# Mean-of-squares matmul for the differential-attention sub-norm in `mix_out`, moved from one fp32 product to a high/low F32R pair in borrowed buffers

A Trainium2 kernel in raw Bass, reviewed for correctness before it was run.

## The reference

~~~python
import math
import jax, jax.numpy as jnp
from jax import lax
import numpy as np
D_MODEL = 1024
BATCH = 1
SEQ = 2048
DEPTH = 1
CHUNK = 64
N_META = 16
Q_BLOCK = 128
MIX_WIDTH = D_MODEL
EPS = 1e-6
NEG = -1e30
DA_HEADS = 4
DA_WIDTH = MIX_WIDTH // 2
DA_V_DIM = DA_WIDTH // DA_HEADS
DA_HEAD_DIM = DA_V_DIM // 2
DA_QK = DA_HEADS * 2 * DA_HEAD_DIM
MLA_HEADS = 4
MLA_WIDTH = MIX_WIDTH - DA_WIDTH
MLA_V = MLA_WIDTH // MLA_HEADS
MLA_NOPE = 128
MLA_ROPE = 64
MLA_Q_RANK = D_MODEL // 4
MLA_KV_RANK = D_MODEL // 8
ROPE_THETA = 10000.0
IN_SIZES = (DA_QK, DA_QK, DA_WIDTH, MLA_Q_RANK, MLA_KV_RANK, MLA_ROPE)
IN_WIDTH = sum(IN_SIZES)
IN_SPLITS = tuple(int(s) for s in np.cumsum(IN_SIZES)[:-1])
D_FF = 4 * D_MODEL
kernel_name = "hymba_diffattn_mla_sandwich_block"
def _rms(x, g):
    xf = x.astype(jnp.float32)
    y = xf * lax.rsqrt(jnp.mean(xf * xf, axis=-1, keepdims=True) + EPS)
    return (y * g.astype(jnp.float32)).astype(x.dtype)
def _chunk_ids(pos):
    return jnp.where(pos < N_META, 0, (pos - N_META) // CHUNK + 1)
def _chunk_mask(qpos, kpos):
    return _chunk_ids(kpos)[None, :] <= _chunk_ids(qpos)[:, None]
def _sweep_query_blocks(fn, qs, L):
    n_blk = -(-L // Q_BLOCK)
    Lp = n_blk * Q_BLOCK
    def prep(q):
        b, h, _, d = q.shape
        q = jnp.pad(q, ((0, 0), (0, 0), (0, Lp - L), (0, 0)))
        return jnp.moveaxis(q.reshape(b, h, n_blk, Q_BLOCK, d), 2, 0)
    qpos = jnp.arange(Lp, dtype=jnp.int32).reshape(n_blk, Q_BLOCK)
    out = lax.map(lambda a: fn(a[0], *a[1]), (qpos, tuple(prep(q) for q in qs)))
    nb, b, h, qb, dv = out.shape
    out = jnp.moveaxis(out, 0, 2).reshape(b, h, Lp, dv)
    return out[:, :, :L]
def _rope_tables(L):
    inv_freq = 1.0 / (ROPE_THETA ** (jnp.arange(0, MLA_ROPE, 2, dtype=jnp.float32) / MLA_ROPE))
    ang = jnp.arange(L, dtype=jnp.float32)[:, None] * inv_freq[None, :]
    return jnp.cos(ang), jnp.sin(ang)
def _rope(x, cos, sin):
    half = x.shape[-1] // 2
    x1, x2 = x[..., :half], x[..., half:]
    c = cos.astype(x.dtype)
    s = sin.astype(x.dtype)
    return jnp.concatenate([x1 * c - x2 * s, x2 * c + x1 * s], axis=-1)
def _diff_attention(q, k, v, lq1, lk1, lq2, lk2, g_sub, lambda_init):
    B, L, _ = q.shape
    q = q.reshape(B, L, DA_HEADS, 2, DA_HEAD_DIM).transpose(0, 2, 1, 3, 4)
    k = k.reshape(B, L, DA_HEADS, 2, DA_HEAD_DIM).transpose(0, 2, 1, 3, 4)
    q1, q2 = q[..., 0, :], q[..., 1, :]
    k1, k2 = k[..., 0, :], k[..., 1, :]
    v = v.reshape(B, L, DA_HEADS, DA_V_DIM).transpose(0, 2, 1, 3)
    f32 = jnp.float32
    lam = (jnp.exp(jnp.sum(lq1.astype(f32) * lk1.astype(f32)))
           - jnp.exp(jnp.sum(lq2.astype(f32) * lk2.astype(f32))) + lambda_init)
    slopes = 2.0 ** (-8.0 * jnp.arange(1, DA_HEADS + 1, dtype=f32) / DA_HEADS)
    scale = DA_HEAD_DIM ** -0.5
    kpos = jnp.arange(L, dtype=jnp.int32)
    def blk(qp, q1b, q2b):
        mask = _chunk_mask(qp, kpos)
        dist = jnp.abs(qp[:, None] - kpos[None, :]).astype(f32)
        bias = jnp.where(mask[None], -slopes[:, None, None] * dist[None], NEG)
        s1 = jnp.einsum('bhqd,bhkd->bhqk', q1b, k1).astype(f32) * scale + bias
        s2 = jnp.einsum('bhqd,bhkd->bhqk', q2b, k2).astype(f32) * scale + bias
        a = jax.nn.softmax(s1, axis=-1) - lam * jax.nn.softmax(s2, axis=-1)
        return jnp.einsum('bhqk,bhkv->bhqv', a.astype(v.dtype), v)
    o = _sweep_query_blocks(blk, (q1, q2), L)
    o = _rms(o, g_sub) * (1.0 - lambda_init)
    return o.transpose(0, 2, 1, 3).reshape(B, L, DA_WIDTH)
def _mla(cq, ckv, kr, g_q, w_q_up, g_kv, w_kv_up, cos, sin):
    B, L, _ = cq.shape
    q = (_rms(cq, g_q) @ w_q_up).reshape(B, L, MLA_HEADS, MLA_NOPE + MLA_ROPE)
    q_nope = q[..., :MLA_NOPE]
    q_rope = _rope(q[..., MLA_NOPE:], cos[:, None, :], sin[:, None, :])
    kv = (_rms(ckv, g_kv) @ w_kv_up).reshape(B, L, MLA_HEADS, MLA_NOPE + MLA_V)
    k_nope, v = kv[..., :MLA_NOPE], kv[..., MLA_NOPE:]
    k_rope = _rope(kr, cos, sin)
    q = jnp.concatenate([q_nope, q_rope], axis=-1).transpose(0, 2, 1, 3)
    k = jnp.concatenate(
        [k_nope, jnp.broadcast_to(k_rope[:, :, None, :], (B, L, MLA_HEADS, MLA_ROPE))],
        axis=-1).transpose(0, 2, 1, 3)
    v = v.transpose(0, 2, 1, 3)
    scale = (MLA_NOPE + MLA_ROPE) ** -0.5
    kpos = jnp.arange(L, dtype=jnp.int32)
    def blk(qp, qb):
        bias = jnp.where(_chunk_mask(qp, kpos), 0.0, NEG).astype(jnp.float32)
        s = jnp.einsum('bhqd,bhkd->bhqk', qb, k).astype(jnp.float32) * scale + bias
        p = jax.nn.softmax(s, axis=-1)
        return jnp.einsum('bhqk,bhkv->bhqv', p.astype(v.dtype), v)
    o = _sweep_query_blocks(blk, (q,), L)
    return o.transpose(0, 2, 1, 3).reshape(B, L, MLA_WIDTH)
def setup_inputs(seed: int = 0) -> dict:
    key = jax.random.key(seed)
    ks = jax.random.split(key, 24)
    f32 = jnp.float32
    def nrm(k, shape, scale):
        return jax.random.normal(k, shape, f32) * scale
    def gain(k, shape):
        return 1.0 + 0.02 * jax.random.normal(k, shape, f32)
    return {
        "x": nrm(ks[0], (BATCH, SEQ, D_MODEL), 1.0),
        "meta_tokens": nrm(ks[1], (N_META, D_MODEL), 1.0),
        "g_attn_pre": gain(ks[2], (DEPTH, D_MODEL)),
        "w_in": nrm(ks[3], (DEPTH, D_MODEL, IN_WIDTH), D_MODEL ** -0.5),
        "da_lambda_q1": nrm(ks[4], (DEPTH, DA_HEAD_DIM), 0.1),
        "da_lambda_k1": nrm(ks[5], (DEPTH, DA_HEAD_DIM), 0.1),
        "da_lambda_q2": nrm(ks[6], (DEPTH, DA_HEAD_DIM), 0.1),
        "da_lambda_k2": nrm(ks[7], (DEPTH, DA_HEAD_DIM), 0.1),
        "g_da_sub": gain(ks[8], (DEPTH, DA_V_DIM)),
        "g_mla_q": gain(ks[9], (DEPTH, MLA_Q_RANK)),
        "w_mla_q_up": nrm(ks[10], (DEPTH, MLA_Q_RANK, MLA_HEADS * (MLA_NOPE + MLA_ROPE)), MLA_Q_RANK ** -0.5),
        "g_mla_kv": gain(ks[11], (DEPTH, MLA_KV_RANK)),
        "w_mla_kv_up": nrm(ks[12], (DEPTH, MLA_KV_RANK, MLA_HEADS * (MLA_NOPE + MLA_V)), MLA_KV_RANK ** -0.5),
        "w_o": nrm(ks[13], (DEPTH, MIX_WIDTH, D_MODEL), MIX_WIDTH ** -0.5),
        "g_attn_post": gain(ks[14], (DEPTH, D_MODEL)),
        "g_mlp_pre": gain(ks[15], (DEPTH, D_MODEL)),
        "w_ff1": nrm(ks[16], (DEPTH, D_MODEL, D_FF), D_MODEL ** -0.5),
        "w_ff2": nrm(ks[17], (DEPTH, D_FF, D_MODEL), D_FF ** -0.5),
        "g_mlp_post": gain(ks[18], (DEPTH, D_MODEL)),
    }
def reference(x, meta_tokens, g_attn_pre, w_in, da_lambda_q1, da_lambda_k1, da_lambda_q2,
              da_lambda_k2, g_da_sub, g_mla_q, w_mla_q_up, g_mla_kv, w_mla_kv_up, w_o,
              g_attn_post, g_mlp_pre, w_ff1, w_ff2, g_mlp_post):
    B = x.shape[0]
    meta = jnp.broadcast_to(meta_tokens.astype(x.dtype)[None], (B, N_META, D_MODEL))
    h = jnp.concatenate([meta, x], axis=1)
    L = h.shape[1]
    cos, sin = _rope_tables(L)
    for l in range(DEPTH):
        lambda_init = 0.8 - 0.6 * math.exp(-0.3 * l)
        u = _rms(h, g_attn_pre[l])
        proj = u @ w_in[l]
        q_da, k_da, v_da, cq, ckv, kr = jnp.split(proj, IN_SPLITS, axis=-1)
        y_da = _diff_attention(q_da, k_da, v_da, da_lambda_q1[l], da_lambda_k1[l],
                               da_lambda_q2[l], da_lambda_k2[l], g_da_sub[l], lambda_init)
        y_mla = _mla(cq, ckv, kr, g_mla_q[l], w_mla_q_up[l], g_mla_kv[l], w_mla_kv_up[l], cos, sin)
        mix = jnp.concatenate([y_da, y_mla], axis=-1) @ w_o[l]
        h = h + _rms(mix, g_attn_post[l])
        u = _rms(h, g_mlp_pre[l])
        f = jnp.square(jax.nn.relu(u @ w_ff1[l])) @ w_ff2[l]
        h = h + _rms(f, g_mlp_post[l])
    return h[:, N_META:]
_drawn_inputs = setup_inputs
def setup_inputs(seed=0):
    import zlib
    import numpy as np
    out = dict(_drawn_inputs(seed))
    spreads = {}
    factors = {'g_da_sub': 26.389,
     'g_mla_q': 8.0,
     'g_mla_kv': 8.0,
     'g_attn_post': 10.396,
     'g_mlp_pre': 38.593,
     'g_mlp_post': 62.882,
     'da_lambda_k1': 4.626,
     'da_lambda_q2': 4.882}
    for name, (base, spread) in spreads.items():
        noise = np.random.default_rng([zlib.crc32(name.encode()), seed]).standard_normal(out[name].shape)
        drawn = base * np.exp(spread * noise) if base else spread * noise
        out[name] = __import__('jax').numpy.asarray(drawn.astype(out[name].dtype))
    for name, factor in factors.items():
        out[name] = (out[name] * factor).astype(out[name].dtype)
    return out
~~~

## The kernel before

This version passed the check below.

Parts that the change does not touch are left out, as marked.

~~~python
import math
from contextlib import ExitStack
import numpy as np
import concourse.bass as bass
from concourse import mybir
F32 = mybir.dt.float32
F32R = mybir.dt.float32r
ALU = mybir.AluOpType
ACT = mybir.ActivationFunctionType
AX = mybir.AxisListType
P = 128
D = 1024
SEQ = 2048
META = 16
L = SEQ + META
CHUNK = 64
NT = SEQ // P
KD = D // P
EPS = 1e-6
NEG = -1e30
LOWEST = -3.0e38
DA_H, DA_HD, DA_V = 4, 64, 128
MLA_H, NOPE, ROPE, MLA_V = 4, 128, 64, 128
QR, KVR = 256, 128
DFF = 4096
DA_W = DA_H * DA_V
C_Q, C_KV, C_R = 3 * DA_W, 3 * DA_W + QR, 3 * DA_W + QR + KVR
IN_W = C_R + ROPE
LAMBDA_INIT = 0.8 - 0.6 * math.exp(-0.0)
DA_SCALE = DA_HD ** -0.5
MLA_SCALE = (NOPE + ROPE) ** -0.5
TOK_CHUNKS = [(0, META)] + [(META + 512 * i, 512) for i in range(SEQ // 512)]
LP = 2176
U0 = LP - L
R0, RP = 16, 2080
EVEN_CHUNKS = [(0, META + 3 * P)] + [(META + P * t, P * n) for t, n in ((3, 4), (7, 3), (10, 3), (13, 3))]
TILES = [(0, META)] + [(META + P * i, P) for i in range(NT)]
# ... lines 38 to 45 left out
def aligned(nc, ctx, name, shape, dt=F32, side="left"):
    n = math.prod(shape[1:])
    tile = ctx.enter_context(nc.sbuf_tensor(name, [shape[0], n + -n % (P if n >= P else 32)], dt, side=side))[:, 0:n]
    names = ["a", "b", "c", "d"][:len(shape) - 1]
    return tile if len(names) == 1 else tile.rearrange(f"p ({' '.join(names)}) -> p {' '.join(names)}", **dict(zip(names, shape[1:])))
class Memory:
# ... lines 52 to 58 left out
    def ps(self, name, cols=512):
        return self.ctx.enter_context(self.nc.psum_tensor(name, [P, cols], F32))
    def sem(self, name):
        self.sems.append(self.nc.alloc_semaphore(name))
# ... lines 63 to 91 left out
def in_proj(nc, io, scr, u_hi, u_lo, ident, g_col, eps, cv_w, up, shared):
    NM, NQ, FIRST, STEP = 2 * DA_W // P, len(EVEN_CHUNKS), 2, 2
    EARLY = [(q, m) for q in range(NQ) for m in range(FIRST)]
    SLOT = [0, 0, 1, 1, 2, 3, 4, 2, 3, 4]
    AHEAD, SEEN = 6, [sum(c0 < e0 + n for c0, _ in TILES) for e0, n in EVEN_CHUNKS]
    w_hi, w_lo, o_hi, o_lo, stored = shared.w_hi, shared.w_lo, shared.o_hi, shared.o_lo, shared.stored
    with ExitStack() as ctx:
        mem = Memory(nc, ctx, io.used)
        NX = 4
# ... lines 101 to 357 left out
CV_W = 512
CV_FIRST = (0, 2, 3, 1)
CV_C = QR + KVR + ROPE
CV_COLS = [[(0, C_Q, CV_C)], [(0, 2 * DA_W, DA_W)]]
def cv_proj(nc, io, scr, u_hi, u_lo, ident, g_col, eps, cv_w, up, shared, ahead):
    W = CV_W
    NP = 4
    with ExitStack() as ctx:
# ... lines 366 to 389 left out
        N = len(TILES)
        KP = KD // NP
# ... lines 392 to 580 left out
NQF, NR = MLA_H * NOPE, MLA_H * ROPE
WQ = NQF + 2 * NR
UP_Q_LOADS = 4 * (QR // P) + 1
# ... lines 584 to 607 left out
def load_up_weights(sp, io, up, at):
    HALF = ROPE // 2
# ... lines 610 to 626 left out
def mla_up(nc, io, scr, ident, up, ahead, shared):
    KQ = QR // P
    NPC = SEQ // 512
    with ExitStack() as ctx:
        mem = Memory(nc, ctx, io.used)
        NS = UP_OUTS
# ... lines 633 to 647 left out
        NB = 8
# ... lines 649 to 656 left out
        TURN_K, TURN_V = 0, 1 + KQ
# ... lines 658 to 662 left out
        WO_AT = {jobs.index(("rope", piece, 0)): piece - 2 for piece in (2, 3)}
        LAST = 4
# ... lines 665 to 833 left out
UP_OUTS = 8
# ... lines 835 to 851 left out
KEY_PIECES = [(0, GROUP0_W)] + [(GROUP0_W + 512 * q, 512) for q in range(NT // 4 - 1)]
AHEAD_WORDS = LP + 4 * 512 + 4 * DA_HD
def tiles_ahead(nc, mem, ctx, wide):
    ahead = Arrays()
    sb = lambda name, shape, dt: aligned(nc, ctx, f"ahead_{name}", shape, dt)
# ... lines 857 to 874 left out
def load_first_keys(sp, scr, ahead, g):
    c0, n = KEY_PIECES[g]
    cols = slice(c0, c0 + n)
    for j, src in enumerate((scr.qk_hi, scr.qk_lo)):
        for half in range(2):
            sp.dma_start(f32(ahead.keys[half * 64:half * 64 + 64, j::2, cols]),
                         by_component(src, DA_H, cols)).then_inc(ahead.start_loaded[g], 16)
def load_first_head(sp, io, scr, ahead, g):
    load_first_keys(sp, scr, ahead, g)
# ... lines 884 to 905 left out
def attention(nc, io, scr, ident, ahead, latent):
    H = DA_H
    COMPS = 2
    NG = NT // 4
    scale = DA_SCALE
    with ExitStack() as ctx:
# ... lines 912 to 919 left out
        NPT = 8
        NTB = 3
# ... lines 922 to 929 left out
        NSB = 4
# ... lines 931 to 948 left out
        LATE = len(late.jobs)
        chunks = [(i, c, k0, n) for i in range(NT) for c in range(COMPS) for k0, n in row_chunks(i)]
        NCH = len(chunks)
        tiles_of = lambda g: 1 + 4 * (g + 1)
        NKT = sum(tiles_of(g) for g in range(NG))
        kt_base = [sum(tiles_of(a) for a in range(g)) for g in range(NG)]
        KEY_LOADS = 4
        START_LOADS = 1 + KEY_LOADS
        Q_LOADS = 2
# ... lines 958 to 1025 left out
        PHASES = (((0, 1), ((1, 3),), 0.2, 7), ((2,), ((0, 0), (0, 1)), 0.15, 7), ((3,), ((0, 2),), 0.2, 7))
        SCALE_AFTER, END_AFTER = 2, 5
        STEPS = head_steps()
# ... lines 1029 to 1051 left out
        LATE_AT = {max(3, 2 * j + 4): j for j in range(LATE)}
        LATE_COPY_AT = {n + 2: j for n, j in LATE_AT.items()}
        stage = Programs()
        @stage.sync
        def _(sp):
            def load_keys(h, u):
                for j, src in enumerate((scr.qk_hi, scr.qk_lo)):
                    for half in range(2):
                        sp.dma_start(f32(keys[u][half * 64:half * 64 + 64, j::2, :]),
                                     by_component(src, h + DA_H, slice(0, L))).then_inc(keys_loaded[u], 16)
            def load_bias(h, u):
                sp.dma_start(bias[u][:, :], flat(io.bias[ds(h, 1), :, :])).then_inc(bias_loaded[u], 16)
            def load_latent():
                for j, src in enumerate((scr.c_hi, scr.c_lo)):
                    sp.dma_start(f32(ahead.keys[:, 2 * j:2 * j + 2, :]), src[:, 2:4, :]).then_inc(ahead.latent_loaded, 16)
                sp.dma_start(ahead.bias[:, :], io.bias[DA_H, :, :]).then_inc(ahead.latent_loaded, 16)
            def load_v(h, g):
                cols = ds(h * P, P)
# ... lines 1070 to 1240 left out
        def _(pe):
# ... lines 1242 to 1272 left out
            def turn(h, g, t, u, **at):
                if t == 0:
                    pe.wait_ge(probs_ready, NT * h + 4 * g + 4)
                    if isinstance(h, int) and (h, g) == (0, 0):
                        pe.wait_ge(late_copied, LATE)
                        pe.wait_ge(ahead.ropes_added, MLA_H // 2 * (SEQ // 512))
                n, (k0, rows_of) = kt_base[g] + t, key_cols(t)
                if n >= NTB:
# ... lines 1281 to 1302 left out
class MixStart:
    W_AHEAD = 4
    def __init__(self, nc, mem, ctx, wide, latent):
# ... lines 1306 to 1320 left out
        with ExitStack() as place:
            place.enter_context(nc.psum_tensor("mix_ps_filler", [P, D], F32))
            self.ps_m0 = place.enter_context(nc.psum_tensor("ff_ps_m0", [P, D], F32))
# ... lines 1324 to 1327 left out
def load_mix_w(sp, scr, work, mix, k):
    sp.wait_ge(mix.w_lo_ready, k - 3)
    sp.dma_start(work[:, k % 4], scr.w_vo[k - DA_H]).then_inc(mix.w_loaded[k % 4], 16)
def load_mix_y(sp, scr, mix, t, u):
    sp.dma_start(mix.y[:, u], scr.yT[:, :, ds(t * P, P)].rearrange("f p t -> p f t")).then_inc(mix.y_loaded[u], 16)
def latent_attention(nc, io, scr, ident, work, ahead, mix):
    H = MLA_H
    NG = NT // 4
    scale = MLA_SCALE
    with ExitStack() as ctx:
# ... lines 1338 to 1345 left out
        NPT = 8
        NTB = 3
# ... lines 1348 to 1357 left out
        NSB = 4
# ... lines 1359 to 1374 left out
        NCH = len(chunks)
        tiles_of = lambda g: 1 + 4 * (g + 1)
        NKT = sum(tiles_of(g) for g in range(NG))
        kt_base = [sum(tiles_of(a) for a in range(g)) for g in range(NG)]
        Q_LOADS = 3
# ... lines 1380 to 1403 left out
        SPLITS = {first_chunk(0): [("split_q", 0, 1)], first_chunk(6): [("split_q", 0, 2)],
# ... lines 1405 to 1440 left out
        PHASES = (((0, 1), ((1, 3),), 0.2, 7), ((2,), ((0, 0), (0, 1)), 0.15, 7), ((3,), ((0, 2),), 0.2, 7))
        SCALE_AFTER = 2
        STEPS = head_steps()
# ... lines 1444 to 1466 left out
        def _(sp):
            def load_q(h, pair, u, g):
                load_latent_q(sp, scr, ahead, h, pair, u, g)
            def store(h, g):
                sp.wait_ge(o_copied, NG * h + g + 1)
                sp.dma_start(flat(scr.yT[ds(h + DA_H, 1), :, 512 * g:512 * g + 512]), o_out[:, g % 2]).then_inc(o_stored[g % 2], 16)
            def q_read(h, g):
                sp.wait_ge(q_split, 2 * (NG * h + g) + 2)
# ... lines 1475 to 1497 left out
            for sem in ahead.o_stored:
                sp.wait_ge(sem, 16 * 2 * DA_H)
            head(0, 0, 0)
            with sp.Fori(0, H // 2 - 1) as j:
# ... lines 1502 to 1514 left out
        def _(pool):
# ... lines 1516 to 1519 left out
            pool.wait_ge(scores_read, NCH * H)
            pool.memset(eps[:, :], EPS).then_inc(const_set, 1)
            pool.memset(ones, 1.0 / DA_V).then_inc(const_set, 1)
            pool.wait_ge(w_o_loaded, 32)
            pool.tensor_scalar(g_sub[:, 1:2], g_sub[:, 0:1], 1.0 - LAMBDA_INIT, 1.0, ALU.mult, ALU.mult).then_inc(gain_made, 1)
            pool.wait_ge(gain_made, 1)
            for k in range(DA_H):
                pool.tensor_scalar(work[:, k], work[:, k], g_sub[:, 1:2], 1.0, ALU.mult, ALU.mult).then_inc(mix.w_gained, 1)
        @stage.scalar
        def _(act):
# ... lines 1530 to 1541 left out
            def out(h, g, **at):
                act.wait_ge(pv_done, NKT * h + kt_base[g] + tiles_of(g))
                if first_head(h) and g < 2:
                    act.wait_ge(ahead.o_stored[g], 16 * 2 * DA_H)
                else:
                    act.wait_ge(o_stored[g % 2], 16 * (2 * h + g // 2))
# ... lines 1548 to 1568 left out
            def last_high(h, g, t, **at):
                high(h, g, t, **at)
                if t == 2:
                    act.wait_ge(scores_ready, NCH * H)
                    act.wait_ge(const_set, 2)
                    act.wait_ge(mix.y_loaded[0], 16)
                    act.activation(sq.rearrange("p (f t) -> p f t", f=DA_H), mix.y[:, 0, 0:DA_H], ACT.Square).then_inc(mix.sq_ready, 1)
                if t == 6:
                    act.wait_ge(mix.mean_ready, 1)
                    act.activation(y_rstd, ps_s[0][:, :], ACT.Ln, bias=eps[:, :]).then_inc(mix.log_ready, 1)
                    act.wait_ge(mix.log_ready, 1)
# ... lines 1580 to 1588 left out
        def _(dve):
# ... lines 1590 to 1640 left out
            def last_low(h, g, t, **at):
                low(h, g, t, **at)
                if t == 7:
                    dve.wait_ge(mix.rstd_ready, 1)
                    dve.tensor_tensor(mix.y[:, 0, 0:DA_H], mix.y[:, 0, 0:DA_H], y_rstd.rearrange("p (f t) -> p f t", f=DA_H),
                                      ALU.mult).then_inc(mix.normed, 1)
                if t == 10:
# ... lines 1648 to 1654 left out
        def _(pe):
# ... lines 1656 to 1698 left out
            def last_turn(h, g, t, u, **at):
                turn(h, g, t, u, **at)
                if t == 4:
                    pe.wait_ge(mix.sq_ready, 1)
                    pe.wait_ge(scores_read, NCH * H)
                    pe.matmul(ps_s[0][:, :], ones, sq, start=True, stop=True).then_inc(mix.mean_ready, 1)
            heads(pe, {"chunk": scores, "turn": turn, "product": product}, {"turn": last_turn})
            pe.wait_ge(mix.y_lo_ready, 1)
# ... lines 1707 to 1710 left out
GROUPS = (16, 16, 8, 8, 8, 8)
FF1_GROUPS = 2
KH = KD // 2
KINDS = ("p1", "p5", "p6", "p3", "p7", "p2", "p4")
SUMS = {"p5": 0, "p6": 1, "p7": 2, "p4": 3}
PIECES = ("c11", "c12", "c21", "c22")
# ... lines 1717 to 1730 left out
class Ring:
    JOBS = {2: 1, 6: 2, 10: 3, 19: 4, 23: 5}
# ... lines 1733 to 1763 left out
def store_sum(sp, scr, ring, g, kind):
    i, slot = {"p5": (0, 0), "p7": (1, 1), "p6": (2, 2), "p4": (3, 0)}[kind]
    sp.wait_ge(ring.t_made, ring.sums_before(g) + 1 + i)
    sp.dma_start(scr.t[g, SUMS[kind]], ring.tile[slot][:, :, :]).then_inc(ring.t_stored, 16)
# ... lines 1768 to 1805 left out
class First:
    def __init__(self, nc, mem, mix):
        self.mv_hi, self.mv_lo, self.st_hi, self.st_lo = {}, {}, {}, {}
        for k in KINDS[:2]:
            self.mv_hi[k], self.mv_lo[k] = (mem.sb(f"ff_mv_{s}_{k}", [P, KH, 512], F32R) for s in ("hi", "lo"))
            self.st_hi[k], self.st_lo[k] = (mem.sb(f"ff_st_{s}_{k}", [P, KH, P], F32R) for s in ("hi", "lo"))
        self.mv_hi_ready, self.mv_lo_ready, self.st_hi_ready, self.st_lo_ready, self.sum_made, self.product_done = (
            mem.sem(f"ff_{s}") for s in ("mv_hi_ready", "mv_lo_ready", "st_hi_ready", "st_lo_ready", "sum_made", "product_done"))
        self.s1_taken, self.s5_taken = (mem.sem(f"ff_{s}_taken") for s in ("s1", "s5"))
        self.pieces = mem.sb("ff_pieces", [P, 8 * 512])
        self.h_stored, self.u_stored = ([mem.sem(f"ff_{s}_stored{u}") for u in range(2)] for s in ("h", "u"))
        self.ps_x = mem.ps("ff_ps_x0")
        self.ps_r = mem.ps("ff_ps_r")
        mem.ps("ff_ps_m0_place", D)
        self.ps_m = [mix.ps_m0, mem.ps("ff_ps_m1", D)]
    def more_stationary(self, nc, ctx):
        for k in KINDS[2:4]:
            self.st_hi[k], self.st_lo[k] = (aligned(nc, ctx, f"ff_st_{s}_{k}", [P, KH, P], F32R) for s in ("hi", "lo"))
        self.s1, self.s5 = (aligned(nc, ctx, f"ff_{s}", [P, 512]) for s in ("s1", "s5"))
    def more_moving(self, wide):
        for i, k in enumerate(KINDS[2:4]):
            self.mv_hi[k], self.mv_lo[k] = (wide[:, 2 * i + j, 0:4 * 512].rearrange("p (k n) -> p k n", k=KH) for j in range(2))
    def sums(self):
        return {"p5": self.ps_r[:, :], "p6": self.ps_m[0][:, 512:D], "p7": self.ps_m[1][:, 0:512], "p3": self.ps_m[1][:, 512:D]}
    def wait_stored(self, engine, *which):
        for sems in which:
            for sem in sems:
                engine.wait_ge(sem, 16 * NT // 2)
def mix_out(nc, io, scr, work, ident, edge, ring, raw, early, mix):
    with ExitStack() as ctx:
        mem = Memory(nc, ctx, io.used)
        xres, hn = work[:, 0:2], work[:, 2:4]
        w_hi, w_lo = (had + [rest[:, k] for k in range(KD - len(had))] for had, rest in
                      ((had, mem.sb(f"mo_w_{s}", [P, KD - len(had), D], F32R)) for s, had in (("hi", mix.w_hi), ("lo", mix.w_lo))))
        ones = mix.v_raw[:, 2 * KD]
        g_post = mix.o_out[:, :, :].rearrange("p a n -> p (a n)")
        y = mix.y
        y_hi, y_lo = [mix.y_hi, mix.y_hi_second], [mix.y_lo, mem.sb("mo_y_lo", [P, KD, P], F32R)[:, :, :]]
        sq = y_rstd = early.pieces[:, 3 * D:3 * D + DA_H * P]
        h = early.pieces[:, 0:2 * D].rearrange("p (u n) -> p u n", u=2)
        eps = mem.sb("mo_eps", [P, 1])
        g_pre = edge[:, KD:2 * KD]
        u_out = early.pieces[:, 2 * D:3 * D].rearrange("p (k t) -> p k t", k=KD)
        stat = mem.sb("mo_stat", [P, 2, 6])
        ps_r, ps_m = early.ps_r, early.ps_m
        ps_t = mem.ps("mo_ps_t", D)
        const_loaded, const_set = mem.sem("mo_const_loaded"), mem.sem("mo_const_set")
        w_loaded, w_hi_ready, w_lo_ready, y_loaded = mix.w_loaded, mix.w_hi_ready, mix.w_lo_ready, mix.y_loaded
        x_loaded = [mem.sem(f"mo_x_loaded{u}") for u in range(2)]
        sq_ready, mean_ready, y_log_ready, y_rstd_ready, y_normed = mix.sq_ready, mix.mean_ready, mix.log_ready, mix.rstd_ready, mix.normed
        y_hi_ready, y_lo_ready, mix_ready = mix.y_hi_ready, mix.y_lo_ready, mem.sem("mo_mix_ready")
        stat_step = mem.sem("mo_stat_step")
        post_ready, h_ready, hn_ready, hT_ready = (mem.sem(f"mo_{s}_ready") for s in ("post", "h", "hn", "hT"))
        u_ready = mem.sem("mo_u_ready")
        h_stored, u_stored = early.h_stored, early.u_stored
        sums = {k: bank.rearrange("p (k c) -> p k c", k=KH) for k, bank in early.sums().items()}
        def steps(engine, body):
            for s in range(4):
                body(s, s % 2, s // 2, s >= 1, s >= 2, True)
            with engine.Fori(2, FIRST_SUM // 2) as j:
                for u in range(2):
                    body(2 * j + u, u, j, True, True, False)
            for s in range(FIRST_SUM - 1, NT + 2):
                body(s, s % 2, s // 2, s < NT, True, False)
        FIRST_SUM = 9
        QUARTER_AT = (FIRST_SUM, FIRST_SUM + 2, FIRST_SUM + 3)
        QUARTER_TILES = {FIRST_SUM: NT // 4, FIRST_SUM + 2: NT // 2, FIRST_SUM + 3: NT // 2}
        SUM_AT = (FIRST_SUM + 3, FIRST_SUM + 4, FIRST_SUM + 4, FIRST_SUM + 6)
# ... lines 1874 to 1882 left out
        def _(sp):
# ... lines 1884 to 1895 left out
            for n in range(2):
                load_stationary(sp, io, scr, raw, n)
            def body(s, u, nth, prep, post, first):
                if not post:
                    return
                if prep:
                    hold(sp, y_lo_ready, s - 1)
                    load_mix_y(sp, scr, mix, s, u)
                if isinstance(s, int) and s == FIRST_SUM + 4:
                    store_sum(sp, scr, ring, 0, "p5")
                if isinstance(s, int) and s == FIRST_SUM + 5:
                    sp.wait_ge(ring.t_made, 3)
# ... lines 1908 to 1917 left out
                sp.dma_start(io.out[0, cols, :], h[:, u]).then_inc(h_stored[u], 16)
                if prep:
                    load_x(s, u)
                if isinstance(s, int) and s in QUARTER_AT:
# ... lines 1922 to 1935 left out
        def _(pool):
            pool.memset(ones[:, :], 1.0 / DA_V).then_inc(const_set, 1)
            pool.memset(eps[:, :], EPS).then_inc(const_set, 1)
            def body(s, u, nth, prep, post, first):
                if not post:
                    return
                if not first:
                    pool.wait_ge(hT_ready, s - 3)
                pool.wait_ge(stat_step, 6 * (s - 1))
                pool.nop(nofuse=True)
                pool.tensor_scalar(hn[:, u], h[:, u], stat[:, u, 5:6], 1.0, ALU.mult, ALU.mult).then_inc(hn_ready, 1)
            steps(pool, body)
        @stage.scalar
        def _(act):
            act.wait_ge(const_set, 2)
            def split_w(k):
                if k >= 4:
# ... lines 1953 to 1956 left out
            def split_stationary(kind, src):
                act.activation(early.st_hi[kind][:, :, :], src, ACT.Copy).then_inc(early.st_hi_ready, 1)
            def rstd(src, s, u, at):
                n = 6 * (s - 2) + at
                act.activation(hn[:, u], src, ACT.Square, accum_out=stat[:, u, at:at + 1]).then_inc(stat_step, 1)
                act.wait_ge(stat_step, n + 1)
                act.activation(stat[:, u, at + 1:at + 2], stat[:, u, at:at + 1], ACT.Ln, bias=eps[:, :], scale=1.0 / D).then_inc(stat_step, 1)
                act.wait_ge(stat_step, n + 2)
                act.activation(stat[:, u, at + 2:at + 3], stat[:, u, at + 1:at + 2], ACT.Exp, scale=-0.5).then_inc(stat_step, 1)
            def body(s, u, nth, prep, post, first):
                if post:
                    act.wait_ge(mix_ready, s - 1)
                    rstd(ps_m[u][:, :], s, u, 0)
                if prep:
                    act.wait_ge(y_loaded[u], 16 * nth + 16)
                    act.activation(sq[:, :].rearrange("p (f t) -> p f t", f=DA_H), y[:, u, 0:DA_H], ACT.Square).then_inc(sq_ready, 1)
                if isinstance(s, int) and s == NT + 1:
                    act.wait_ge(ring.t_made, 3)
                    split_moving("p6", ring.tile[2][:, :, :])
                    split_stationary("p6", sums["p6"])
                    act.wait_ge(early.product_done, 1)
                    act.activation(early.s1[:, :], early.ps_x[:, :], ACT.Copy).then_inc(early.s1_taken, 1)
                if post:
                    act.wait_ge(h_ready, s - 1)
                    rstd(h[:, u], s, u, 3)
                if prep:
                    act.wait_ge(mean_ready, s + 1)
                    act.activation(y_rstd[:, :], ps_r[:, :], ACT.Ln, bias=eps[:, :]).then_inc(y_log_ready, 1)
                    act.wait_ge(y_log_ready, s + 1)
                    act.activation(y_rstd[:, :], y_rstd[:, :], ACT.Exp, scale=-0.5).then_inc(y_rstd_ready, 1)
                    act.wait_ge(y_normed, s + 1)
                    act.activation(y_hi[u], y[:, u], ACT.Copy).then_inc(y_hi_ready, 1)
# ... lines 1989 to 1996 left out
                if isinstance(s, int) and s == FIRST_SUM + 3:
                    act.wait_ge(ring.t_made, 1)
                    split_moving("p5", ring.tile[0][:, :, :])
                if isinstance(s, int) and s == NT:
                    act.wait_ge(early.sum_made, 2)
                    split_stationary("p5", sums["p5"])
                if isinstance(s, int) and s == NT + 1:
                    act.wait_ge(early.product_done, 2)
# ... lines 2005 to 2009 left out
            steps(act, body)
        @stage.vector
        def _(dve):
            def split_w(k):
                dve.wait_ge(w_hi_ready, k + 1)
                dve.tensor_tensor(w_lo[k], work[:, k % 4], f32(w_hi[k]), ALU.subtract).then_inc(w_lo_ready, 1)
            def split_moving(kind, src):
                dve.wait_ge(early.mv_hi_ready, KINDS.index(kind) + 1)
                dve.tensor_tensor(early.mv_lo[kind][:, :, :], src, f32(early.mv_hi[kind][:, :, :]),
                                  ALU.subtract).then_inc(early.mv_lo_ready, 1)
            def split_stationary(kind, src):
                dve.wait_ge(early.st_hi_ready, KINDS.index(kind) + 1)
                dve.tensor_tensor(early.st_lo[kind][:, :, :], src, f32(early.st_hi[kind][:, :, :]),
                                  ALU.subtract).then_inc(early.st_lo_ready, 1)
            def body(s, u, nth, prep, post, first):
                if post:
                    if not first:
                        dve.wait_ge(h_stored[u], 16 * (nth - 1))
                        dve.wait_ge(hn_ready, s - 3)
                    else:
                        dve.wait_ge(const_loaded, 32)
                    dve.wait_ge(stat_step, 6 * (s - 2) + 3)
                    dve.scalar_tensor_tensor(out=h[:, u], in0=ps_m[u][:, :], scalar=stat[:, u, 2:3], in1=g_post[:, :],
                                             op0=ALU.mult, op1=ALU.mult).then_inc(post_ready, 1)
                    dve.wait_ge(x_loaded[u], 16 * nth)
                    dve.wait_ge(post_ready, s - 1)
                    dve.tensor_tensor(h[:, u], h[:, u], xres[:, u], ALU.add).then_inc(h_ready, 1)
                if prep:
                    dve.wait_ge(y_rstd_ready, s + 1)
                    dve.tensor_tensor(y[:, u, 0:DA_H], y[:, u, 0:DA_H], y_rstd[:, :].rearrange("p (f t) -> p f t", f=DA_H),
                                      ALU.mult).then_inc(y_normed, 1)
                    dve.wait_ge(y_hi_ready, s + 1)
                    dve.tensor_tensor(y_lo[u], y[:, u], f32(y_hi[u]), ALU.subtract).then_inc(y_lo_ready, 1)
                if isinstance(s, int) and s == FIRST_SUM + 2:
                    split_moving("p1", ring.tile[0][:, :, :])
                    split_stationary("p1", raw.tile[:, 0, 0, 0:KH])
                for i in range(4):
                    if isinstance(s, int) and s == SUM_AT[i]:
                        make_sum(dve, ring, 0, i)
                if isinstance(s, int) and s == FIRST_SUM + 3:
                    split_moving("p5", ring.tile[0][:, :, :])
                a11, a12, a21, a22 = (raw.tile[:, 0, r, KH * i:KH * i + KH] for r in range(2) for i in range(2))
                if isinstance(s, int) and s == NT:
                    dve.wait_ge(raw.loaded[0], 32)
                    dve.tensor_tensor(sums["p5"], a21, a22, ALU.add).then_inc(early.sum_made, 1)
                    dve.wait_ge(early.sum_made, 1)
                    dve.tensor_tensor(sums["p6"], sums["p5"], a11, ALU.subtract).then_inc(early.sum_made, 1)
                    split_stationary("p5", sums["p5"])
                if isinstance(s, int) and s == NT + 1:
                    split_moving("p6", ring.tile[2][:, :, :])
# ... lines 2060 to 2063 left out
                    split_stationary("p3", sums["p3"])
                if post and not (isinstance(s, int) and s == NT + 1):
                    gain_u(dve, s, u, nth)
                if isinstance(s, int) and s == 0:
# ... lines 2068 to 2071 left out
        def _(pe):
            pe.wait_ge(const_set, 2)
            def product(u, half, blocks=range(KD)):
                cols = slice(512 * half, 512 * half + 512)
# ... lines 2076 to 2078 left out
            def first_tile():
                product(1, 1, range(mix.W_AHEAD))
                for k in range(mix.W_AHEAD, KD):
                    pe.wait_ge(w_lo_ready, k + 1)
                    product(1, 0, (k,))
            def first_product(kind, bank, start=True):
                pe.wait_ge(early.mv_lo_ready, KINDS.index(kind) + 1)
                pe.wait_ge(early.st_lo_ready, KINDS.index(kind) + 1)
                for k in range(KH):
                    for i, (w, a) in enumerate(((early.st_hi, early.mv_hi), (early.st_hi, early.mv_lo), (early.st_lo, early.mv_hi))):
                        m = pe.matmul(bank, w[kind][:, k], a[kind][:, k], start=start and k == 0 and i == 0, stop=k == KH - 1 and i == 2,
                                      skip_group_check=True)
                m.then_inc(early.product_done, 1)
            def body(s, u, nth, prep, post, first):
                has_product = not isinstance(s, int) or 1 <= s <= NT
                if has_product:
                    pe.wait_ge(y_lo_ready, s)
                    if not isinstance(s, int) or s >= 3:
                        pe.wait_ge(post_ready, s - 2)
                    if isinstance(s, int) and s == 1:
                        first_tile()
                    else:
                        product(u, 0)
                if prep:
                    pe.wait_ge(sq_ready, s + 1)
                    pe.matmul(ps_r[:, :], ones[:, :], sq[:, :], start=True, stop=True).then_inc(mean_ready, 1)
                if has_product:
                    first = isinstance(s, int) and s == 1
                    product(u, 1, range(mix.W_AHEAD, KD) if first else range(KD)).then_inc(mix_ready, 1)
                if isinstance(s, int) and s == NT + 1:
                    first_product("p1", early.ps_x[:, :])
                    pe.wait_ge(post_ready, NT - 1)
                    first_product("p5", ps_m[0][:, 0:512])
                    pe.wait_ge(early.s1_taken, 1)
                    first_product("p6", early.ps_x[:, :], start=False)
                if post:
                    pe.wait_ge(hn_ready, s - 1)
                    if not (isinstance(s, int) and s == 2):
                        pe.wait_ge(u_ready, s - 2)
                    for k in range(KD):
                        m = pe.transpose(ps_t[:, k * P:(k + 1) * P], hn[:, u, k * P:(k + 1) * P], ident[:, :])
# ... lines 2120 to 2122 left out
def mlp(nc, io, scr, ring, raw, early, wide, mixing):
    NFF1 = first_of(FF1_GROUPS)
    PLAIN, SUMMED = first_of(FF1_GROUPS + 1), first_of(len(GROUPS) - 1)
    LAST = first_of(len(GROUPS)) - 1
    with ExitStack() as ctx:
        mem = Memory(nc, ctx, io.used)
        mv_hi, mv_lo, st_hi, st_lo = early.mv_hi, early.mv_lo, early.st_hi, early.st_lo
        mem.sb("ff_st_p6_p3_s1_s5", [P, 4 * KH * P + 2 * 512])
        for k in KINDS[4:]:
            mv_hi[k], mv_lo[k] = (mem.sb(f"ff_mv_{s}_{k}", [P, KH, 512], F32R) for s in ("hi", "lo"))
            st_hi[k], st_lo[k] = (mem.sb(f"ff_st_{s}_{k}", [P, KH, P], F32R) for s in ("hi", "lo"))
        s1, s5 = early.s1, early.s5
        u2, u3 = (mem.sb(f"ff_{s}", [P, 512]) for s in ("u2", "u3"))
        piece = {s: [early.pieces[:, 1024 * i + 512 * u:1024 * i + 512 * u + 512] for u in range(2)] for i, s in enumerate(PIECES)}
        eps = mem.sb("ff_eps", [P, 1])
        sq = mem.sb("ff_sq", [P, 2, 2, 2])
        stat = mem.sb("ff_stat", [P, 2, 3, 2])
        g_post = ring.tile[0][:, 0:2, :]
# ... lines 2141 to 2156 left out
        eps_set, gain_loaded, last_loaded = (mem.sem(f"ff_{s}") for s in ("eps_set", "gain_loaded", "last_loaded"))
        sq_ready, mean_ready, log_ready, rstd_ready, normed = (mem.sem(f"ff_{s}") for s in ("sq_ready", "mean_ready", "log_ready", "rstd_ready", "normed"))
        all_made = len(KINDS) * len(GROUPS)
        NFIN = len(PIECES)
        LAST_ORDER = ("c11", "c12", "c21", "c22")
        LAST_SQUARES = ("c12", "c22", "c11", "c21")
        GAIN_ORDER = ("c12", "c11", "c22", "c21")
# ... lines 2164 to 2168 left out
        def done(kind, n):
            if kind == "p1":
                return 7 * n if n else 1
            if kind == "p4":
                return 7 * n + (8 if n < LAST else 7)
            return 7 * n - 1 + {"p5": 3, "p6": 4, "p3": 5, "p7": 6, "p2": 7}[kind]
        def split_count(kind, n):
            if kind == "p1":
                return 7 * n if n else 1
            if kind == "p4":
                return 7 * n + (8 if n < LAST else 7)
            return 7 * n + {"p5": 2, "p6": 3, "p3": 4, "p7": 5, "p2": 6}[kind]
        def moving_count(kind, g):
            return len(KINDS) * g + KINDS.index(kind) + 1
        def sum_count(kind, n):
            return 4 * n + {"p5": 1, "p7": 2, "p6": 3, "p3": 4}[kind]
        def hid_count(name, n):
            return 4 * n + {"c12": 1, "c22": 2, "c11": 3, "c21": 4}[name]
# ... lines 2187 to 2211 left out
        def _(sp):
# ... lines 2213 to 2246 left out
            def middle(n):
# ... lines 2248 to 2253 left out
                if n in ring.JOBS:
                    for kind in ("p5", "p7"):
                        store_sum(sp, scr, ring, ring.JOBS[n], kind)
                if n - 1 in ring.JOBS:
# ... lines 2258 to 2327 left out
        def _(act):
            def split(kind, n):
# ... lines 2330 to 2333 left out
                if n:
                    act.wait_ge(product_done, done(kind, n - 1))
                act.activation(st_hi[kind][:, :, :], stationary(kind, n % 2), ACT.Copy).then_inc(st_hi_ready, 1)
            def moving(kind, g):
                if (kind, g) == ("p7", 0):
# ... lines 2339 to 2354 left out
            def squares(n, names):
                u = n % 2
                act.wait_ge(mv_lo_ready, all_made)
                for name in names:
# ... lines 2359 to 2364 left out
                    if n == LAST:
                        act.wait_ge(sq_ready, NFIN * (n - SUMMED))
                    elif i >= NFIN:
                        act.wait_ge(sq_ready, i - NFIN + 1)
                    if n >= SUMMED + 2:
                        act.wait_ge(mean_ready, n - SUMMED - 1)
                    act.activation(junk[:, PIECES.index(name), :], piece[name][u], ACT.Square,
                                   accum_out=sq[:, u, half, row:row + 1]).then_inc(sq_ready, 1)
            def rstd(n, r0, r1):
                u, k = n % 2, n - SUMMED + r0
                act.wait_ge(mean_ready, k + 1)
                if n >= SUMMED + 2:
                    act.wait_ge(normed, NFIN * (n - SUMMED - 1))
# ... lines 2378 to 2381 left out
            for n in range(LAST + 1):
                u = n % 2
                if n == 0:
# ... lines 2385 to 2392 left out
                    moving("p4", 0)
                    for kind in ("p5", "p6", "p3", "p7", "p2"):
                        split(kind, 1)
                    continue
# ... lines 2397 to 2428 left out
        def _(dve):
            def made_sums(n):
# ... lines 2431 to 2435 left out
                to = {k: stationary(k, u) for k in ps_sum}
                dve.tensor_tensor(to["p5"], a21, a22, ALU.add).then_inc(sum_made, 1)
                dve.tensor_tensor(to["p7"], a11, a21, ALU.subtract).then_inc(sum_made, 1)
                dve.wait_ge(sum_made, sum_count("p5", n))
                dve.tensor_tensor(to["p6"], to["p5"], a11, ALU.subtract).then_inc(sum_made, 1)
                dve.wait_ge(sum_made, sum_count("p6", n))
                dve.tensor_tensor(to["p3"], a12, to["p6"], ALU.subtract).then_inc(sum_made, 1)
# ... lines 2443 to 2463 left out
            def mean(n, r0, r1):
                u, k = n % 2, n - SUMMED
                dve.wait_ge(sq_ready, NFIN * k + (2 + r1 if n == LAST else 2 * r1))
                if k >= 2:
                    dve.wait_ge(log_ready, k - 1)
                dve.tensor_tensor(stat[:, u, 0, r0:r1], sq[:, u, 0, r0:r1], sq[:, u, 1, r0:r1], ALU.add).then_inc(mean_ready, 1)
            def scale(n, names, r0, r1):
                u, k = n % 2, n - SUMMED
# ... lines 2472 to 2608 left out
SCRATCH = {
# ... lines 2610 to 2618 left out
def build(nc, ins, out):
# ... lines 2620 to 2624 left out
    (scr.qk_hi, scr.qk_lo, scr.c_hi, scr.c_lo, scr.v, scr.latent, scr.mq, scr.mqr, scr.w_vo, scr.yT, scr.u, scr.t, scr.hid,
     scr.acc) = (nc.dram_tensor(f"scr_{n}", s, F32).ap() for n, s in SCRATCH.items())
    with ExitStack() as ctx:
        mem = Memory(nc, ctx, io.used)
        ident = mem.sb("ident", [P, P])
        edge = ctx.enter_context(nc.sbuf_tensor("right_edge", [P, 88], F32, side="right"))
# ... lines 2631 to 2723 left out
def constants():
# ... lines 2725 to 2728 left out
    trig_fm = np.ascontiguousarray(np.tile(trig_tm[META:].transpose(2, 1, 0), (2, 1, 1)))
# ... lines 2730 to 2738 left out
INPUTS = ["x", "meta_tokens", "g_attn_pre", "w_in", "da_lambda_q1", "da_lambda_k1", "da_lambda_q2", "da_lambda_k2", "g_da_sub",
          "g_mla_q", "w_mla_q_up", "g_mla_kv", "w_mla_kv_up", "w_o", "g_attn_post", "g_mlp_pre", "w_ff1", "w_ff2", "g_mlp_post"]
COLUMNS = ("g_attn_pre", "g_da_sub", "g_mla_q", "g_mla_kv", "g_mlp_pre")
# ... lines 2742 to 2747 left out
def kernel(**inputs):
# ... lines 2749 to 2752 left out
    ins = [nc.dram_tensor(f"in_{n}", a.shape, mybir.dt.from_np(a.dtype), kind="ExternalInput").ap() for n, a in arrays.items()]
    out = nc.dram_tensor("out", (1, SEQ, D), F32, kind="ExternalOutput").ap()
# ... lines 2755 to 2758 left out
~~~

## The change

For tiles 1 to 15, `mix_out` broadcasts the per-head mean of squares over the partitions with a matmul by a matrix of 1/128, so far in plain fp32. The change splits the squares into a rounded F32R high part on ScalarE and an F32R remainder on VectorE, then accumulates two F32R matmuls into the same PSUM bank, keeping the precision with cheaper passes. The high and low parts borrow `st_hi["p5"]` and `st_lo["p5"]`, which the MLP start does not need until step `NT`. An F32R copy of the ones matrix sits in the tail of a `wide` row, beyond the columns that the moving operands take.

~~~diff
--- before.py
+++ after.py
@@ -1822,8 +1822,9 @@
         for k in KINDS[2:4]:
             self.st_hi[k], self.st_lo[k] = (aligned(nc, ctx, f"ff_st_{s}_{k}", [P, KH, P], F32R) for s in ("hi", "lo"))
         self.s1, self.s5 = (aligned(nc, ctx, f"ff_{s}", [P, 512]) for s in ("s1", "s5"))
     def more_moving(self, wide):
+        self.ones = wide[:, 0, SEQ:SEQ + P]
         for i, k in enumerate(KINDS[2:4]):
             self.mv_hi[k], self.mv_lo[k] = (wide[:, 2 * i + j, 0:4 * 512].rearrange("p (k n) -> p k n", k=KH) for j in range(2))
     def sums(self):
         return {"p5": self.ps_r[:, :], "p6": self.ps_m[0][:, 512:D], "p7": self.ps_m[1][:, 0:512], "p3": self.ps_m[1][:, 512:D]}
@@ -1846,8 +1847,10 @@
         eps = mem.sb("mo_eps", [P, 1])
         g_pre = edge[:, KD:2 * KD]
         u_out = early.pieces[:, 2 * D:3 * D].rearrange("p (k t) -> p k t", k=KD)
         stat = mem.sb("mo_stat", [P, 2, 6])
+        sq_hi, sq_lo, ones_r = early.st_hi["p5"], early.st_lo["p5"], early.ones
+        sq_hi_ready, sq_lo_ready, ones_made = mem.sem("mo_sq_hi_ready"), mem.sem("mo_sq_lo_ready"), mem.sem("mo_ones_made")
         ps_r, ps_m = early.ps_r, early.ps_m
         ps_t = mem.ps("mo_ps_t", D)
         const_loaded, const_set = mem.sem("mo_const_loaded"), mem.sem("mo_const_set")
         w_loaded, w_hi_ready, w_lo_ready, y_loaded = mix.w_loaded, mix.w_hi_ready, mix.w_lo_ready, mix.y_loaded
@@ -1969,8 +1972,13 @@
                     rstd(ps_m[u][:, :], s, u, 0)
                 if prep:
                     act.wait_ge(y_loaded[u], 16 * nth + 16)
                     act.activation(sq[:, :].rearrange("p (f t) -> p f t", f=DA_H), y[:, u, 0:DA_H], ACT.Square).then_inc(sq_ready, 1)
+                    if isinstance(s, int) and s == 1:
+                        act.wait_ge(const_set, 2)
+                        act.activation(ones_r, ones[:, :], ACT.Copy).then_inc(ones_made, 1)
+                    act.wait_ge(sq_ready, s + 1)
+                    act.activation(sq_hi, sq[:, :].rearrange("p (f t) -> p f t", f=DA_H), ACT.Copy).then_inc(sq_hi_ready, 1)
                 if isinstance(s, int) and s == NT + 1:
                     act.wait_ge(ring.t_made, 3)
                     split_moving("p6", ring.tile[2][:, :, :])
                     split_stationary("p6", sums["p6"])
@@ -2021,8 +2029,12 @@
                 dve.wait_ge(early.st_hi_ready, KINDS.index(kind) + 1)
                 dve.tensor_tensor(early.st_lo[kind][:, :, :], src, f32(early.st_hi[kind][:, :, :]),
                                   ALU.subtract).then_inc(early.st_lo_ready, 1)
             def body(s, u, nth, prep, post, first):
+                def square_low():
+                    dve.wait_ge(sq_hi_ready, s)
+                    dve.tensor_tensor(sq_lo, sq[:, :].rearrange("p (f t) -> p f t", f=DA_H),
+                                      f32(sq_hi), ALU.subtract).then_inc(sq_lo_ready, 1)
                 if post:
                     if not first:
                         dve.wait_ge(h_stored[u], 16 * (nth - 1))
                         dve.wait_ge(hn_ready, s - 3)
@@ -2030,11 +2042,15 @@
                         dve.wait_ge(const_loaded, 32)
                     dve.wait_ge(stat_step, 6 * (s - 2) + 3)
                     dve.scalar_tensor_tensor(out=h[:, u], in0=ps_m[u][:, :], scalar=stat[:, u, 2:3], in1=g_post[:, :],
                                              op0=ALU.mult, op1=ALU.mult).then_inc(post_ready, 1)
+                    if prep:
+                        square_low()
                     dve.wait_ge(x_loaded[u], 16 * nth)
                     dve.wait_ge(post_ready, s - 1)
                     dve.tensor_tensor(h[:, u], h[:, u], xres[:, u], ALU.add).then_inc(h_ready, 1)
+                if prep and not post:
+                    square_low()
                 if prep:
                     dve.wait_ge(y_rstd_ready, s + 1)
                     dve.tensor_tensor(y[:, u, 0:DA_H], y[:, u, 0:DA_H], y_rstd[:, :].rearrange("p (f t) -> p f t", f=DA_H),
                                       ALU.mult).then_inc(y_normed, 1)
@@ -2099,10 +2115,13 @@
                         first_tile()
                     else:
                         product(u, 0)
                 if prep:
-                    pe.wait_ge(sq_ready, s + 1)
-                    pe.matmul(ps_r[:, :], ones[:, :], sq[:, :], start=True, stop=True).then_inc(mean_ready, 1)
+                    if isinstance(s, int) and s == 1:
+                        pe.wait_ge(ones_made, 1)
+                    pe.wait_ge(sq_lo_ready, s)
+                    pe.matmul(ps_r[:, :], ones_r, sq_hi, start=True, stop=False)
+                    pe.matmul(ps_r[:, :], ones_r, sq_lo, start=False, stop=True).then_inc(mean_ready, 1)
                 if has_product:
                     first = isinstance(s, int) and s == 1
                     product(u, 1, range(mix.W_AHEAD, KD) if first else range(KD)).then_inc(mix_ready, 1)
                 if isinstance(s, int) and s == NT + 1:
~~~

## The check

The check is the build for the chip, then a run in the instruction-level simulator with its race detector on. The run must end, and the outputs must be finite and agree with the reference within bounds. The ways it can end:

A. it passes
B. a data race: two accesses to the same memory (SBUF, PSUM or DRAM) that nothing orders, a PSUM bank conflict among them
C. a semaphore race: a wait that different increments can meet, or an increment or clear that is not ordered with a wait and can change what the wait sees
D. deadlock or hang: instructions wait on each other for ever, whether the build finds the cycle, the simulator stops, or the run times out
E. NaN or inf turns up in an output or on the way
F. wrong values: finite, but they differ from the reference by more than the check allows
G. a read of memory that was never written or still holds another tile's data, or an access out of bounds
H. the build refuses the kernel: no space, an operand or instruction that the hardware rules do not allow, or a check of the builder such as low-precision accumulation
I. the chip stops the program with an error

## The review, before the run

**Trips and counts.** `steps` gives `prep` for s = 1..15: unrolled 1..3, then the Fori with j = 2, 3 (s = 4..7), then 8..15. `mix.sq_ready` already holds 1 from tile 0 in `latent_attention`, so `act.wait_ge(sq_ready, s + 1)` is exact. `sq_hi_ready` and `sq_lo_ready` are new and reach s at step s. The waits `dve.wait_ge(sq_hi_ready, s)` and `pe.wait_ge(sq_lo_ready, s)` match. Each has one incrementing engine. `square_low` runs once per step: inside `post` for s = 2..15, and through `if prep and not post` at s = 1. Steps 16 and 17 call it nowhere.

**`sq`, which is also `y_rstd`.** ACT writes the square and VectorE now reads it as well. ACT's `Ln` overwrites it only after `mean_ready` s + 1. That comes from PE behind `sq_lo_ready`, so VectorE's read is finished. The next Square follows ACT's wait on `y_normed`. Safe.

**`sq_hi`, `sq_lo`.** The readers at step s are VectorE and PE. ACT's rewrite at s + 1 follows its own wait on `mean_ready` s + 1. The first matmul has no increment, but matmuls complete in program order (the Trainium skill, "TensorE: Matmul & The Clock Gate"), so the second one's increment covers both. VectorE's rewrite follows `sq_hi_ready` s + 1, hence the same wait.

**Return of the p5 buffers.** `split_stationary("p5", ...)` runs at s == NT = 16. ACT has by then waited for `mean_ready` 16, and VectorE for `y_rstd_ready` 16. Nothing visible uses st p5 earlier; p1 has its own tiles. The `st_hi_ready` and `st_lo_ready` counts are untouched.

**PSUM.** `ps_r` is a whole bank. The pair is start=True/stop=False, then start=False/stop=True, with no other matmul between. The first clears the written-bits and the second adds, as the PSUM page of the Trainium skill describes. ACT's read in `Ln` finishes (`y_log_ready`) before the chain that leads to the next matmul. VectorE's p5 sum in `ps_r` comes at step 16, after `y_rstd_ready` 16.

**Deadlock.** The new edge makes `h_ready` s-1 depend on ACT's `sq_hi` at step s, hence on `y_loaded` for tile s. ACT issues `sq_hi` before `act.wait_ge(h_ready, s - 1)`. SP issues `load_mix_y` for s at the start of its body, before the output store of that step, behind `y_lo_ready` s-1 from step s-2. PE's mean at s needs VectorE's post operation at s, which needs `mix_ready` s-1 from PE's previous step. No cycle. At s = 1, `ones_made` comes before ACT's first wait on `mean_ready`.

**Ones copy.** ACT has waited for `const_set` 2 and writes all 128 columns before PE reads them. Old key readers in `wide` are done: ACT waited for `scores_ready` NCH * H in the latent tail. The mv p6 and p3 views stop at column 2048, so they do not overlap 2048:2176.

**Numerics.** 1/128 is a power of two, so rounding it to F32R loses nothing. High plus low is the kernel's usual split, and only the low part's rounding is lost.

**Least trust.** `wide[:, 0, SEQ:SEQ + P]` needs rows of at least 2176 words, and nothing from `MixStart` such as `y_hi_second` may lie in that tail. The allocation is not shown; 2176 equals `LP`, L padded to 128, which fits. `early.ones` must exist before `mix_out` starts, so `more_moving` must be called first. The moving operand is [P, 4, 128] against a [P, 512] output, and `sq_hi` is passed without slicing. Both are legal if the builder compares element counts and `mem.sb` returns a view as `aligned` does. Three more semaphores must fit in the 256 on the core, of which some are reserved.

A 0.72, B 0.06, C 0.02, D 0.03, E 0.01, F 0.04, G 0.03, H 0.08, I 0.01

Forecast: A

## The result

The version passed the check. It also gave the right result on a Trainium2 chip.

## An earlier try

An earlier version of this change failed with a data race:

~~~text
RaceCondition: Single-core race (core 0)
WRITE(ff_st_hi_p6) without proper synchronization with prior op READ(mo_w_hi) which is DVE instruction #2089, but this WRITE is only synchronized with DVE instructions through #2088.
Prior Instruction I-16488 : DVE TensorTensor wait:S[mo_w_hi_ready]>=5 out=[dt.float32r@mo_w_lo_set:[[4096, 128], [1, 1024]]] in=[dt.float32@work_set:[[4096, 128], [1, 1024]], dt.float32@mo_w_hi_set:[[4096, 128], [1, 1024]]] op=AluOpType.subtract  update:S[mo_w_lo_ready]++1
Current Instruction I-12285 : ACT Activation wait:S[mo_const_set]>=2 out=[dt.float32r@ff_st_hi_p6_set:[[512, 128], [1, 128]]] in=[dt.float32@ml_v_raw_set+2048:[[2176, 128], [1, 128]], 0, 1, 0] func=ActivationFunctionType.Copy  update:S[mo_ones_made]++1
~~~

From that version to this one:

~~~diff
--- before.py
+++ after.py
@@ -1817,18 +1817,19 @@
         self.ps_x = mem.ps("ff_ps_x0")
         self.ps_r = mem.ps("ff_ps_r")
         mem.ps("ff_ps_m0_place", D)
         self.ps_m = [mix.ps_m0, mem.ps("ff_ps_m1", D)]
     def more_stationary(self, nc, ctx):
         for k in KINDS[2:4]:
             self.st_hi[k], self.st_lo[k] = (aligned(nc, ctx, f"ff_st_{s}_{k}", [P, KH, P], F32R) for s in ("hi", "lo"))
         self.s1, self.s5 = (aligned(nc, ctx, f"ff_{s}", [P, 512]) for s in ("s1", "s5"))
     def more_moving(self, wide):
+        self.ones = wide[:, 0, SEQ:SEQ + P]
         for i, k in enumerate(KINDS[2:4]):
             self.mv_hi[k], self.mv_lo[k] = (wide[:, 2 * i + j, 0:4 * 512].rearrange("p (k n) -> p k n", k=KH) for j in range(2))
     def sums(self):
         return {"p5": self.ps_r[:, :], "p6": self.ps_m[0][:, 512:D], "p7": self.ps_m[1][:, 0:512], "p3": self.ps_m[1][:, 512:D]}
     def wait_stored(self, engine, *which):
         for sems in which:
             for sem in sems:
                 engine.wait_ge(sem, 16 * NT // 2)
 def mix_out(nc, io, scr, work, ident, edge, ring, raw, early, mix):
@@ -1841,19 +1842,19 @@
         g_post = mix.o_out[:, :, :].rearrange("p a n -> p (a n)")
         y = mix.y
         y_hi, y_lo = [mix.y_hi, mix.y_hi_second], [mix.y_lo, mem.sb("mo_y_lo", [P, KD, P], F32R)[:, :, :]]
         sq = y_rstd = early.pieces[:, 3 * D:3 * D + DA_H * P]
         h = early.pieces[:, 0:2 * D].rearrange("p (u n) -> p u n", u=2)
         eps = mem.sb("mo_eps", [P, 1])
         g_pre = edge[:, KD:2 * KD]
         u_out = early.pieces[:, 2 * D:3 * D].rearrange("p (k t) -> p k t", k=KD)
         stat = mem.sb("mo_stat", [P, 2, 6])
-        sq_hi, sq_lo, ones_r = early.st_hi["p3"], early.st_lo["p3"], early.st_hi["p6"][:, 0]
+        sq_hi, sq_lo, ones_r = early.st_hi["p5"], early.st_lo["p5"], early.ones
         sq_hi_ready, sq_lo_ready, ones_made = mem.sem("mo_sq_hi_ready"), mem.sem("mo_sq_lo_ready"), mem.sem("mo_ones_made")
         ps_r, ps_m = early.ps_r, early.ps_m
         ps_t = mem.ps("mo_ps_t", D)
         const_loaded, const_set = mem.sem("mo_const_loaded"), mem.sem("mo_const_set")
         w_loaded, w_hi_ready, w_lo_ready, y_loaded = mix.w_loaded, mix.w_hi_ready, mix.w_lo_ready, mix.y_loaded
         x_loaded = [mem.sem(f"mo_x_loaded{u}") for u in range(2)]
         sq_ready, mean_ready, y_log_ready, y_rstd_ready, y_normed = mix.sq_ready, mix.mean_ready, mix.log_ready, mix.rstd_ready, mix.normed
         y_hi_ready, y_lo_ready, mix_ready = mix.y_hi_ready, mix.y_lo_ready, mem.sem("mo_mix_ready")
         stat_step = mem.sem("mo_stat_step")
~~~

## Which parts matter

Each of these was run through the same check:

- the change without its part at lines 1973 to 1973 (from `if isinstance(s, int) and s == NT + 1:`) of the kernel before: deadlocked ("DeadlockException: Deadlock detected! / simulate(): machine quiescent with 20 timeline(s) still parked — deadlock: /   core 0 I-11072: parked on SemWait { wait: SyncWait { sync_type: semaphore, id: 198, ant_name: Some("mo_stat_step"), wait_mode: sem_ge_imm, wait_value: Some(6), wait_reg: None }, receive_overhead_ns: 8 }")
- the change without its part at lines 2037 to 2104 (from `if prep:`) of the kernel before: failed with a data race ("RaceCondition: Single-core race (core 0) / WRITE(ff_pieces) without proper synchronization with prior op READ(ff_pieces) which is Activation instruction #862, but this WRITE is only synchronized with Activation instructions through #860. / Prior Instruction I-12287 : ACT Activation wait:S[mo_y_sq]>=2 out=[dt.float32r@ff_st_hi_p5_set:[[512, 128], [1, 512]]] in=[dt.float32@ff_pieces_set+3072:[[4096, 128], [1, 512]], 0, 1, 0] func=ActivationFunctionType.Copy  update:S[mo_sq_hi_ready]++1")

## Why

**Borrowed p5 tiles.** This was the dangerous choice, and the earlier try shows why. It put the squares in the p3 tiles and the ones in `early.st_hi["p6"][:, 0]`. The detector stopped at the ones copy: a write of `ff_st_hi_p6` against VectorE's read of `mo_w_hi`. Those bytes still held mix weights.

The printed code carries the hint. `more_stationary` makes p6 and p3, and `mlp` reserves their place with `mem.sb("ff_st_p6_p3_s1_s5", ...)`. In `mix_out` they are first filled at `s == NT + 1`, after the last product at step `NT`. The p5 tiles come from `mem.sb` in `First.__init__` and are filled at step `NT`, while PE still runs a product on the weights. Since the version before passed, they cannot share the weights' bytes. An ordering fix for the earlier try would not have been enough, since later products still read `w_hi` (not run).

The two versions differ in both the squares and the ones. Only the p6 write was reported; whether p3 alone would fail is not run.

**Handing p5 back.** At s = 15 ACT waits `act.wait_ge(mean_ready, s + 1)`, which is 16. The second matmul gives that increment, and matmuls complete in order, so PE has finished with both tiles before `split_stationary("p5", ...)` at s = 16.

**`sq`, overwritten as `y_rstd`.** ACT's new copy and VectorE's subtraction both read `sq` before ACT's `Ln` rewrites it. The order runs `sq_hi_ready`, then VectorE, then `sq_lo_ready`, then PE, then `mean_ready`, then `Ln`.

The run without the part from `if prep:` (lines 2037 to 2104) took out the `square_low()` call under `if prep and not post:`, which serves s = 1, and PE's new waits and matmuls; the call after the post operation, inserted before line 2034, lies outside that range. PE then answered to `sq_ready` alone, and the detector reported a write of `ff_pieces` not ordered after ACT's copy into `ff_st_hi_p5`. The copy's printed wait, `S[mo_y_sq]>=2`, is `sq_ready` at s = 1. Orders through #860 against a read at #862 fit Square, ones copy, high copy. The write fits `Ln`, though its instruction is not printed. On that reading, program order on ACT was not accepted as an order.

**Deadlock.** In ACT's code the high copy stands before `act.wait_ge(h_ready, s - 1)`. In VectorE's code `square_low()` stands before the addition that increments `h_ready`. Had ACT's copy come after its wait, VectorE would hold the addition behind `sq_hi_ready` while ACT held the copy behind `h_ready` (not run).

With ACT's part removed the kernel did deadlock. At s = 1 VectorE waits for `sq_hi_ready` 1, PE for `ones_made` 1 and ACT for `mean_ready` 2. The reported wait, `mo_stat_step` at 6, fits Pool's `pool.wait_ge(stat_step, 6 * (s - 1))` at s = 2, downstream of that knot.

**PSUM and values.** `start=True, stop=False` followed by `start=False, stop=True` on the same whole bank, with nothing between on PE, gives one sum. On the chip a second `start=True` would have kept only the low part (not run). 1/128 is a power of two.

**Not settled.** The layout of `wide` and what lay in columns 2048 to 2175 before are not visible. The pass shows that the slice exists and that the write is ordered. No run isolates the precision of the split or any gain in time.

## On a chip

The chip run gave the right result, but it is one run and nothing shown says how close it came to other timings. The Trainium skill's page "PSUM — Partial Sum Buffer" says that a mistaken accumulation group gives wrong numbers and no error, so the comparison with the reference is what vouches for the two-matmul sum on the chip. That the order holds at every timing rests on the semaphore chain in the code and the race detector's pass.

## The review in hindsight

The forecast was right. Two steps decided it: following VectorE's new read of `sq` through `sq_lo_ready` and `mean_ready` to `Ln`, and placing the return of p5 at s = 16 behind `mean_ready` 16. The run with the `if prep:` part left out fits the same chain being needed for ACT's own high copy, a reader of `sq` that the review did not name there.

One other step was weak.

"Nothing visible uses st p5 earlier" looks for uses of the tile and not for other tiles on the same bytes, which is how the earlier try failed. The stronger argument was in printed code: p5 is allocated in `First.__init__` and filled at step `NT`, while the mix weights are still read.

It also left open whether the [P, 4, 128] operand is accepted. That caution was fair before a run; the printed access pattern `[[512, 128], [1, 512]]` shows the tile as one contiguous run.

## What to carry to other kernels

When a change borrows a buffer that looks idle, check which other tiles share its bytes and when they die: a buffer whose first use comes only after another tile's last read may be that tile's memory. When a new read is added to a buffer that is later rewritten, trace the order from that read to the rewrite, even when both are on one engine. When an engine's new wait stands before an increment that others need, check that the producer's code reaches its increment without waiting for that one.
